# A change to a kernel

A Trainium2 kernel in raw Bass. Each change is traced through the code before it is run; then its result is given, and at the end why.

## The inputs

From the reference program:

~~~python
D_MODEL = 1024
BATCH = 1
SEQ = 256
DEPTH = 2
D_MIX = D_MODEL
DIFF_WIDTH = D_MIX // 2
DSA_WIDTH = D_MIX - DIFF_WIDTH
DIFF_HEADS = 4
DIFF_V_DIM = DIFF_WIDTH // DIFF_HEADS
DIFF_QK_DIM = DIFF_V_DIM // 2
DSA_HEADS = 4
DSA_HEAD_DIM = DSA_WIDTH // DSA_HEADS
IDX_HEADS = 8
IDX_DIM = 64
INDEX_TOPK = 256
ROPE_THETA = 500000.0
ROPE_FRACTION = 4
Q_BLOCK = 128
NORM_EPS = 1e-6
SUBLN_EPS = 1e-5
LN_EPS = 1e-6
SPLIT_SIZES = (
    DIFF_WIDTH, DIFF_WIDTH, DIFF_WIDTH, DIFF_WIDTH,
    DSA_WIDTH, DSA_WIDTH, DSA_WIDTH, DSA_WIDTH,
    IDX_HEADS * IDX_DIM, IDX_DIM, IDX_HEADS,
)
N_IN = sum(SPLIT_SIZES)
SPLIT_OFFSETS = [int(o) for o in np.cumsum(SPLIT_SIZES)[:-1]]
kernel_name = 'hybrid_diffattn_dsa_parallel_heads'
_drawn_inputs = setup_inputs
def setup_inputs(seed: int = 0) -> dict:
    key = jax.random.key(seed)
    ks = jax.random.split(key, 14)
    nrm = jax.random.normal
    f32 = jnp.float32
    return {
        'x': nrm(ks[0], (BATCH, SEQ, D_MODEL), f32),
        'positions': jnp.arange(SEQ, dtype=jnp.int32),
        'pre_norm_w': 1.0 + 0.02 * nrm(ks[1], (DEPTH, D_MODEL), f32),
        'post_norm_w': 1.0 + 0.02 * nrm(ks[2], (DEPTH, D_MODEL), f32),
        'w_in': nrm(ks[3], (DEPTH, D_MODEL, N_IN), f32) * D_MODEL ** -0.5,
        'w_out': nrm(ks[4], (DEPTH, D_MIX, D_MODEL), f32) * D_MIX ** -0.5,
        'lambda_q1': 0.1 * nrm(ks[5], (DEPTH, DIFF_QK_DIM), f32),
        'lambda_k1': 0.1 * nrm(ks[6], (DEPTH, DIFF_QK_DIM), f32),
        'lambda_q2': 0.1 * nrm(ks[7], (DEPTH, DIFF_QK_DIM), f32),
        'lambda_k2': 0.1 * nrm(ks[8], (DEPTH, DIFF_QK_DIM), f32),
        'diff_subln_w': 1.0 + 0.02 * nrm(ks[9], (DEPTH, DIFF_V_DIM), f32),
        'idx_k_norm_w': 1.0 + 0.02 * nrm(ks[10], (DEPTH, IDX_DIM), f32),
        'idx_k_norm_b': 0.02 * nrm(ks[11], (DEPTH, IDX_DIM), f32),
    }
def setup_inputs(seed=0):
    import zlib
    import numpy as np
    out = dict(_drawn_inputs(seed))
    spreads = {}
    factors = {}
    for name, (base, spread) in spreads.items():
        noise = np.random.default_rng([zlib.crc32(name.encode()), seed]).standard_normal(out[name].shape)
        drawn = base * np.exp(spread * noise) if base else spread * noise
        out[name] = __import__('jax').numpy.asarray(drawn.astype(out[name].dtype))
    for name, factor in factors.items():
        out[name] = (out[name] * factor).astype(out[name].dtype)
    return out
~~~

## The kernel

This version passes the check below. Parts that the changes do not touch are left out, as marked.

~~~python
from contextlib import ExitStack
import numpy as np
import concourse.bass as bass
from concourse import mybir
F32 = mybir.dt.float32
F32R = mybir.dt.float32r
I32 = mybir.dt.int32
ALU = mybir.AluOpType
ACT = mybir.ActivationFunctionType
AX = mybir.AxisListType
P = 128
DEPTH = 2
SEQ = 256
D_MODEL = 1024
WIDTH = 512
HEADS = 4
E = WIDTH // HEADS
# ... lines 18 to 25 left out
BLOCKS = SEQ // P
# ... lines 27 to 38 left out
IQ, MIXED, DG, SG, DQ, DK, SQ, SK, DV, SV = range(10)
PARTS = (8, 9, 3, 7, 0, 1, 4, 5, 2, 6)
TAIL_N = IDX_DIM + IDX_HEADS
CUT = (TAIL_N + WIDTH) // 2
# ... lines 43 to 52 left out
    return ([(0, 0), (0, 1), (1, 0), (1, 1)] if layer == 0 else [(0, 0), (1, 0), (0, 1), (1, 1)]) + REST
def place(layer, chunk, b):
    return order(layer).index((chunk, b))
HD = DIFF_QK // ROPE_FRACTION // 2
HS = E // ROPE_FRACTION // 2
NF = HD + HS
PRE_N = FREQ_AT + NF
XT_N = PRE_N + KT * SEQ
ROW = dict(lq1=DIFF_QK, lk1=DIFF_QK, lq2=DIFF_QK, lk2=DIFF_QK, ik_w=IDX_DIM, ik_b=IDX_DIM,
           post=D_MODEL, lam_init=1, one_minus=1)
AT = {}
# ... lines 64 to 73 stand in the diff
S_USES = 15
SCORES_IN_O = (2, 3, 8, 9)
SCORES_IN_S = tuple(j for j in range(S_USES) if j not in SCORES_IN_O)
class Count:
    def __init__(self, sem, per_layer, before=0):
        self.sem, self.per_layer, self.before = sem, per_layer, before
    def at(self, layer, n):
        return layer * self.per_layer + (self.before + n)
def build_trunk(nc, x, x_t, rows, w_in, w_out, scratch, out):
    ctx = ExitStack()
    with ctx:
# ... lines 85 to 90 left out
        def count(name, per_layer, before=0):
            return Count(sem(name), per_layer, before)
# ... lines 93 to 101 left out
        nat = sb("nat", [P, 2, BLOCKS, WIDTH])
        v_diff = sb("v_diff", [P, BLOCKS, WIDTH])
# ... lines 104 to 106 left out
        iqT = sb("iqT", [P, BLOCKS * HEADS * P])
        ikT = sb("ikT", [P, SEQ])
        dqT = sb("dqT", [P, BLOCKS * HEADS * P])
        dkT = sb("dkT", [P, HEADS, SEQ])
        sqT = sb("sqT", [P, BLOCKS * HEADS * P])
        skT = iqT[:, :].rearrange("p (f s) -> p f s", f=HEADS)
        xt = sb("xt_pbuf", [P, XT_N])
        pbuf = xt[:, PRE_N:XT_N].rearrange("p (a n) -> p a n", n=WIDTH)
        pT = sb("pT", [P, 3, WIDTH])
        mixn = sb("mixn", [P, 2, WIDTH])
# ... lines 117 to 127 left out
        ms_x, rx, ry = st[:, 8:10], st[:, 10:12], st[:, 14:16]
        ms_o, ro = st[:, 16:24], st[:, 24:32]
        ep = st[:, 32:48]
        lam_s, lam_e, neg_lam = st[:, 48:50], st[:, 50:52], st[:, 52:53]
        ik_st, ik_mv, ik_r, ik_e = st[:, 56:68], st[:, 68:72], st[:, 72:74], st[:, 74:76]
        spare = st[:, 76:77]
        iw = st[:, 80:96]
        neg_max = st[:, 96:112]
        sums = st[:, 112:128]
        inv = st[:, 128:144]
        sum_sq = st[:, 144:152]
# ... lines 139 to 145 stand in the diff
        O = [pb("bank_o0", [P, WIDTH]), pb("bank_o1", [P, WIDTH])]
        def score_bank(j):
            return O[j % 2] if j in SCORES_IN_O else S[j % 2]
        Y = [A, S]
        raw_landed = [count(f"raw_landed{i}", 16 * (UNITS // RING)) for i in range(RING)]
        hi_done = count("hi_done", UNITS)
        lo_done = count("lo_done", UNITS)
        corner_landed = [sem(f"corner_landed{c}") for c in range(2)]
        corner_hi = [sem(f"corner_hi{c}") for c in range(2)]
        corner_lo = sem("corner_lo")
        tile_landed = {k: sem(f"tile_landed{k}") for k in range(1, SINGLE - 1)}
# ... lines 157 to 172 left out
        t_filled = count("t_filled", T_USES, -T_IK)
        t_drained = count("t_drained", T_USES, -T_IK)
        s_filled = count("s_filled", S_USES)
        s_freed = count("s_freed", S_USES)
        exps_done = count("exps_done", S_USES - S_DIFF0)
        idx_used = count("idx_used", S_DIFF0)
        o_filled = count("o_filled", 4)
# ... lines 180 to 185 left out
        ro_ready = count("ro_ready", 2)
        ik_var = count("ik_var", 1)
        ik_rstd = count("ik_rstd", 1)
        ik_ready = count("ik_ready", 1)
        h_hi_done = count("h_hi_done", 4, -4)
        h_lo_done = count("h_lo_done", 4, -4)
        rope_done = count("rope_done", 5)
        iq_filled, iq_copied = sem("iq_filled"), sem("iq_copied")
        iq_squares, iq_landed = sem("iq_squares"), sem("iq_landed")
        dq_squares, sq_squares = count("dq_squares", 1), count("sq_squares", 1)
        iq_put = sem("iq_put")
# ... lines 197 to 205 stand in the diff
        lam_summed = count("lam_summed", 1)
        lam_exped = count("lam_exped", 1)
        y_split = sem("y_split")
        ident_ready = sem("ident_ready")
        neg_half_ready = sem("neg_half_ready")
        causal_ready = sem("causal_ready")
        angles_ready = sem("angles_ready")
        trig_ready = sem("trig_ready")
# ... lines 214 to 220 stand in the diff
        def unit(ring, u):
            return ring[:, u % RING, :, 0:chunk_width(u)]
        def weights(layer, u):
            if u < IN_UNITS:
                width = WIDTHS[u // 2]
                k0, c0, w = u % 2 * HALF * P, sum(WIDTHS[:u // 2]), w_in
            else:
                width = WIDTH
                k0, c0, w = (u - IN_UNITS) // 2 * HALF * P, (u - IN_UNITS) % 2 * WIDTH, w_out
            return w[layer, k0:k0 + HALF * P, c0:c0 + width].rearrange("(k p) n -> p k n", p=P)
# ... lines 231 to 233 left out
        def bank_of(layer, g):
            if layer == 0 and g in (2, 3):
                return S[g - 2]
# ... lines 237 to 250 left out
        y_w = pbuf[:, :, :].rearrange("p (b a) n -> p b (a n)", b=BLOCKS)
        ik_tmp = pbuf[:, 1, 0:2 * BLOCKS * 2 * HD].rearrange("p (t b d) -> p t b d", t=2, b=BLOCKS)
        def gathered(buf, s, parts=slice(0, P), slots=BLOCKS * HEADS):
            return buf[parts, :].rearrange("p (t s) -> p s t", s=slots)[:, s, :]
        def by_column(buf):
            return buf.rearrange("p (j c s) -> p s j c", j=SQUARES, c=LANES)
        block = ctx.enter_context(nc.Block())
        @block.sync
        def _(sp):
            cuts = [0, x_at(1)] + [x_at(FIRST_TILES * q) for q in range(1, 4)] + [XT_N]
            def put(n, buf, written):
                for i in range(SQUARES):
# ... lines 263 to 274 stand in the diff
            def turned(i):
                sp.dma_start(xt[:, cuts[i]:cuts[i + 1]], x_t[:, cuts[i]:cuts[i + 1]]).then_inc(xt_landed[i], 16)
            def first_tile(k, landed):
                sp.dma_start(tile(raw, k), weights(0, 0)[:, k:k + 1, :]).then_inc(landed, 16)
            turned(0)
            turned(1)
            first_tile(1, tile_landed[1])
            turned(2)
            first_tile(2, tile_landed[2])
            first_tile(3, raw_landed[0].sem)
            turned(3)
            sp.dma_start(piece(raw, 1, 0), weights(0, 1)[:, 0:FIRST_TILES, :]).then_inc(piece_landed, 16)
            turned(4)
            sp.dma_start(piece(raw, 1, 1), weights(0, 1)[:, FIRST_TILES:HALF, :]).then_inc(raw_landed[1].sem, 16)
            for u in range(2, RING):
                sp.dma_start(unit(raw, u), weights(0, u)).then_inc(raw_landed[u].sem, 16)
            for b in range(BLOCKS):
                sp.dma_start(xres[:, b, :], x[0, b * P:(b + 1) * P, :]).then_inc(x_landed[b], 16)
            for layer in range(DEPTH):
# ... lines 294 to 315 stand in the diff
                        sp.dma_start(prm[:, :], rows[0:1, :].to_broadcast([P, ROW_N])).then_inc(prm_landed.sem, 16)
                for u in range(RING):
                    if u == 0:
                        put_probs(layer, PS0)
                    if u == 1:
                        get_probs(layer, PS0)
                    if u == 2:
                        put_probs(layer, PS1)
                        get_probs(layer, PS1)
                    if layer < DEPTH - 1:
                        sp.wait_ge(lo_done.sem, lo_done.at(layer, UNITS - RING + u + 1))
                        sp.dma_start(unit(raw, u), weights(layer + 1, u)).then_inc(raw_landed[u].sem, 16)
                if layer < DEPTH - 1:
                    sp.wait_ge(y_read.sem, y_read.at(layer, 2))
                    sp.dma_start(prm[:, :], rows[layer + 1:layer + 2, :].to_broadcast([P, ROW_N])).then_inc(prm_landed.sem, 16)
            for b in range(BLOCKS):
                cuts = LAST_CUTS if b == 1 else CUTS
                for n, part in enumerate(cuts):
                    sp.wait_ge(x_ready.sem, x_ready.at(DEPTH, 2 * b + n + 1))
                    sp.dma_start(out[0, b * P:(b + 1) * P, part], xres[:, b, part]).then_inc(out_landed, 16)
            sp.wait_ge(out_landed, 16 * (len(CUTS) + len(LAST_CUTS)))
        @block.tensor
        def _(pe):
            def turn_x(layer, b):
                for n in range(2):
                    pe.wait_ge(x_ready.sem, x_ready.at(layer, 2 * b + n + 1))
                    pe.wait_ge(t_drained.sem, t_drained.at(layer, 2 * b + n - 1))
                    for k in range(HALF):
                        at = (HALF * n + k) * P
                        mm = pe.transpose(T[n][:, k * P:(k + 1) * P], xres[:, b, at:at + P], ident[:, :])
                    mm.then_inc(t_filled.sem, 1)
            def body(layer):
                def bank_t(j):
                    if layer or j >= T_IK + 2:
                        pe.wait_ge(t_drained.sem, t_drained.at(layer, j - 1))
                    return T[j % 2]
# ... lines 352 to 360 left out
                def turn(j, parts):
                    bank = bank_t(j)
                    for n, part in enumerate(parts):
                        mm = pe.transpose(bank[:, n * P:(n + 1) * P], part, ident[:, :])
                    mm.then_inc(t_filled.sem, 1)
                def turn_nat(j, slot, rope):
                    pe.wait_ge(rope_done.sem, rope_done.at(layer, rope))
                    for n in range(2):
                        turn(j + n, [nat[:, slot, b, f * P:(f + 1) * P] for f in (2 * n, 2 * n + 1) for b in range(BLOCKS)])
# ... lines 370 to 458 left out
                def index_logits(j, b, pairs):
                    banks, n = (bank_s(j), bank_s(j + 1)), P * (b + 1)
                    for i, pair in enumerate(pairs):
                        for odd in range(2):
                            rows_h = slice(IDX_DIM * odd, IDX_DIM * (odd + 1))
                            mm = pe.matmul(banks[odd][:, i * n:(i + 1) * n], gathered(iqT, b * HEADS + pair, rows_h),
# ... lines 465 to 467 left out
                def diff_scores(j, b, heads):
                    banks, n = (bank_s(j), bank_s(j + 1)), P * (b + 1)
                    for i, h in enumerate(heads):
                        for m in range(2):
                            rows_m = slice(DIFF_QK * m, DIFF_QK * (m + 1))
                            mm = pe.matmul(banks[m][:, i * n:(i + 1) * n], gathered(dqT, b * HEADS + h, rows_m),
                                           dkT[rows_m, h, 0:n], start=True, stop=True)
                            if i == len(heads) - 1:
                                mm.then_inc(s_filled.sem, 1)
                def dsa_scores(j, b, heads):
                    bank, n = bank_s(j), P * (b + 1)
                    for i, h in enumerate(heads):
# ... lines 480 to 488 stand in the diff
                    for h, parts in enumerate(tiles):
                        for t, part in enumerate(parts):
# ... lines 491 to 498 stand in the diff
                def out_part(half, b, n):
                    x_hi, x_lo = (m_hi, m_lo) if half == 0 else (h_hi, h_lo)
                    u, tok = IN_UNITS + 2 * half + n, slice(b * P, (b + 1) * P)
                    split = layer == DEPTH - 1 and (b, n) == (1, 1)
                    pe.wait_ge(lo_done.sem, lo_done.at(layer, u + 1))
                    for j, bank in enumerate(ends if split else Y[b][n:n + 1]):
                        width = SPLIT if split else WIDTH
                        part = slice(j * width, (j + 1) * width)
                        for i, (x, w) in enumerate(((x_hi, w_hi), (x_lo, w_hi), (x_hi, w_lo))):
                            for kk in range(HALF):
# ... lines 509 to 525 left out
                if layer == 0:
                    pe.wait_ge(proj_moved.sem, proj_moved.at(layer, 4))
                    pe.wait_ge(rope_done.sem, rope_done.at(layer, 1))
                    for n in range(2):
                        for f in range(HEADS):
                            mm = pe.transpose(S[n][:, f * P:(f + 1) * P], nat[:, 0, n, f * P:(f + 1) * P], ident[:, :])
# ... lines 532 to 535 left out
                turn(T_IK, [ik2[:, b, :, :].rearrange("p t d -> p (t d)") for b in range(BLOCKS)])
                first(8)
                pe.wait_ge(t_drained.sem, t_drained.at(layer, T_IK + 1))
                if layer:
                    pe.wait_ge(iq_landed, 16)
# ... lines 541 to 550 left out
                first(11)
                second(11)
                first(12)
                second(12)
                turn_nat(T_DK, 0, 3)
                first(13)
                pe.wait_ge(t_drained.sem, t_drained.at(layer, T_DK + 2))
                pe.wait_ge(dq_landed.sem, dq_landed.at(layer, dq_landed.per_layer))
                diff_scores(6, 0, range(HEADS))
                diff_scores(8, 1, (0, 1))
                second(13)
# ... lines 562 to 593 stand in the diff
                pe.wait_ge(prob_landed[PS0].sem, prob_landed[PS0].at(layer, 16))
                values(2, 0, v_dsa, [[gathered(pT[:, 0, :], h, slots=HEADS)] for h in range(HEADS)], place(layer, SV, 0) + 1)
                pe.wait_ge(t_drained.sem, t_drained.at(layer, T_MD0 + 1))
                out_part(0, 0, 0)
                turn_mix(T_MS0, 0, 2)
                pe.wait_ge(proj_moved.sem, proj_moved.at(layer, GROUPS))
                out_part(0, 0, 1)
                pe.wait_ge(t_drained.sem, t_drained.at(layer, T_MS0 + 1))
                out_part(1, 0, 0)
                pe.wait_ge(prob_landed[PS1].sem, prob_landed[PS1].at(layer, 16))
                values(3, 1, v_dsa, [[gathered(pT[:, 1:3, :].rearrange("p s n -> p (s n)"), 2 * h + t) for t in range(2)] for h in range(HEADS)],
                       place(layer, SV, 1) + 1)
                out_part(1, 0, 1).then_inc(y_done.sem, 1)
                pe.wait_ge(t_drained.sem, t_drained.at(layer, T_MD1 + 1))
                out_part(0, 1, 0).then_inc(out_unit_used.sem, 1)
                turn_mix(T_MS1, 1, 3)
                out_part(0, 1, 1).then_inc(out_unit_used.sem, 1)
                pe.wait_ge(t_drained.sem, t_drained.at(layer, T_MS1 + 1))
# ... lines 612 to 616 left out
            for _ in range(WARM_UP):
                pe.matmul(O[0][:, 0:P], mixn[:, 0, 0:P], mixn[:, 0, 0:P], start=True, stop=True)
# ... lines 619 to 622 left out
        def _(act):
            def split_hi(layer, u):
                if u >= RING:
# ... lines 626 to 628 left out
                    else:
                        act.wait_ge(proj_done.sem, proj_done.at(layer, place(layer, v // 2, 1) + 1))
                act.wait_ge(raw_landed[u % RING].sem, raw_landed[u % RING].at(layer, 16 * (u // RING + 1)))
                act.activation(unit(w_hi, u), unit(raw, u), ACT.Copy).then_inc(hi_done.sem, 1)
            def x_hi(layer, b):
                for n in range(2):
                    j = 2 * b + n
                    act.wait_ge(t_drained.sem, t_drained.at(layer, j + 1))
                    act.activation(h_hi[:, HALF * n:HALF * (n + 1), b * P:(b + 1) * P],
                                   pT[:, j % 3, :].rearrange("p (k t) -> p k t", k=HALF), ACT.Copy).then_inc(h_hi_done.sem, 1)
            def square_x(layer, b):
# ... lines 640 to 643 left out
                act.activation(nat[:, b, :, :].rearrange("p a n -> p (a n)"), xres[:, b, :], ACT.Square,
                               accum_out=ms_x[:, b:b + 1]).then_inc(x_squared.sem, 1)
            def turned(k):
                act.activation(h_hi[:, k, :], xt[:, x_at(k):x_at(k + 1)], ACT.Copy, scale=pre[:, 0, k:k + 1]).then_inc(turned_hi, 1)
            def high(part, landed, done):
                act.wait_ge(landed, 16)
                act.activation(part(w_hi), part(raw), ACT.Copy).then_inc(done, 1)
            def body(layer):
                def move(g):
# ... lines 653 to 660 left out
                    dst = {DG: gate[:, b, 0, CUT - TAIL_N:WIDTH], SG: gate[:, b, 1, :], DV: v_diff[:, b, :],
                           SV: v_dsa[:, b, :], IQ: nat[:, 0, b, :], DQ: nat[:, 1, b, :], DK: nat[:, 0, b, :],
                           SQ: nat[:, 1, b, :], SK: nat[:, 0, b, :]}[chunk]
                    if g == place(layer, 0, b):
# ... lines 665 to 671 left out
                    root = {DQ: rd, SQ: rs}.get(chunk, rx)
                    act.activation(dst, bank[:, 0:WIDTHS[chunk]], ACT.Silu if chunk in (DG, SG) else ACT.Copy,
                                   scale=root[:, b:b + 1]).then_inc(proj_moved.sem, 1)
                def relu(j):
# ... lines 676 to 678 left out
                    act.activation(pbuf[:, j % 4, :], score_bank(j)[:, :], ACT.Relu).then_inc(s_freed.sem, 1)
                def exps(j, b, n_rows):
                    n, r = P * (b + 1), 4 * (j % 4)
                    act.wait_ge(s_freed.sem, s_freed.at(layer, j + 1))
                    for i in range(n_rows):
                        terms = pbuf[:, j % 4, i * n:(i + 1) * n]
                        ins = act.activation(terms, terms, ACT.Exp, scale=-1.0,
                                             bias=neg_max[:, r + i:r + i + 1], accum_out=sums[:, r + i:r + i + 1])
                    ins.then_inc(exps_done.sem, 1)
                def square_o(b):
                    act.wait_ge(o_filled.sem, o_filled.at(layer, b + 1))
                    for h in range(HEADS):
                        ins = act.activation(mixn[:, b, h * E:(h + 1) * E], O[b][:, h * E:(h + 1) * E], ACT.Square,
                                             accum_out=ms_o[:, HEADS * b + h:HEADS * b + h + 1])
                    ins.then_inc(o_squared.sem, 1)
                def square_y(b, n):
                    def square(bank, width, total, at=0):
                        act.activation(nat[:, b, n, at:at + width], bank[:, 0:width], ACT.Square, scale=D_MODEL ** -0.5,
                                       accum_out=total).then_inc(y_squared.sem, 1)
                    total = ep[:, 2 * b + n:2 * b + n + 1]
                    if layer == DEPTH - 1 and (b, n) == (1, 1):
                        act.wait_ge(y_split, 1)
                        square(ends[0], SPLIT, total)
                        act.wait_ge(y_done.sem, y_done.at(layer, 2))
                        square(ends[1], SPLIT, last_ms, SPLIT)
# ... lines 704 to 797 left out
            turned(0)
            high(lambda ring: corner(ring, 1), corner_landed[1], corner_hi[1])
            act.wait_ge(xt_landed[1], 16)
            turned(1)
            high(lambda ring: tile(ring, 1), tile_landed[1], tile_hi)
            act.wait_ge(xt_landed[2], 16)
            turned(2)
            high(lambda ring: tile(ring, 2), tile_landed[2], tile_hi)
            turned(3)
            high(lambda ring: tile(ring, 3), raw_landed[0].sem, hi_done.sem)
            act.wait_ge(xt_landed[3], 16)
            turned(4)
            turned(5)
            high(lambda ring: piece(ring, 1, 0), piece_landed, piece_hi)
            act.wait_ge(xt_landed[4], 16)
            turned(6)
            turned(7)
# ... lines 815 to 822 left out
        def _(dve):
# ... lines 824 to 827 left out
            def drain_x(layer, b):
                for n in range(2):
                    j = 2 * b + n
                    dve.wait_ge(t_filled.sem, t_filled.at(layer, j + 1))
# ... lines 832 to 834 left out
                    dve.tensor_tensor(pT[:, j % 3, :].rearrange("p (k t) -> p k t", k=HALF),
                                      T[j % 2][:, :].rearrange("p (k t) -> p k t", k=HALF), w, ALU.mult).then_inc(t_drained.sem, 1)
                for n in range(2):
# ... lines 838 to 840 left out
                    dve.tensor_tensor(h_lo[part], pT[:, j % 3, :].rearrange("p (k t) -> p k t", k=HALF),
                                      h_hi[part].bitcast(F32), ALU.subtract).then_inc(h_lo_done.sem, 1)
            def body(layer):
# ... lines 844 to 851 left out
                    settle()
                def drain(j, dst, scale=None):
                    dve.wait_ge(t_filled.sem, t_filled.at(layer, j + 1))
                    if scale is None:
                        ins = dve.tensor_copy(dst, T[j % 2][:, 0:dst.free_size()])
                    else:
                        ins = dve.tensor_scalar(dst, T[j % 2][:, :], scale, None, ALU.mult)
                    ins.then_inc(t_drained.sem, 1)
                def drain_pair(j, dst, scale=None):
                    for n in range(2):
# ... lines 862 to 871 stand in the diff
                    part = (slice(None), slice(0, HALF), slice(b * P, (b + 1) * P))
                    src = T[j % 2][:, :].rearrange("p (k t) -> p k t", k=HALF)
                    if weight is None:
                        link(dve.tensor_copy(dst_hi[part], src))
                        ins = dve.tensor_tensor(dst_lo[part], src, dst_hi[part].bitcast(F32), ALU.subtract)
                    else:
                        link(dve.tensor_scalar(dst_hi[part], src, weight, None, ALU.mult))
                        ins = dve.scalar_tensor_tensor(out=dst_lo[part], in0=src, scalar=weight, in1=dst_hi[part].bitcast(F32),
                                                       op0=ALU.mult, op1=ALU.subtract)
                    ins.then_inc(t_drained.sem, 1)
                def index_key():
                    dve.wait_ge(proj_moved.sem, proj_moved.at(layer, place(layer, MIXED, 1) + 1))
# ... lines 884 to 912 left out
                def index_sum(j, b, heads):
                    dve.wait_ge(s_freed.sem, s_freed.at(layer, j + 1))
                    n = P * (b + 1)
                    for i, h in enumerate(heads):
                        first = causal[:, P:SEQ] if b == 0 else causal[:, :]
                        ins = dve.scalar_tensor_tensor(out=work[b][:, :], in0=pbuf[:, j % 4, i * n:(i + 1) * n],
                                                       scalar=iw[:, IDX_HEADS * b + h:IDX_HEADS * b + h + 1],
                                                       in1=first if h == 0 else work[b][:, :], op0=ALU.mult, op1=ALU.add)
                        if i < len(heads) - 1:
                            link(ins)
                    ins.then_inc(idx_used.sem, 1)
                    dve.wait_ge(idx_used.sem, idx_used.at(layer, j + 1))
                def choose(b, rounds):
                    for _ in range(rounds):
                        link(dve.max(top8[:, :], work[b][:, :]))
                        link(dve.match_replace(work[b][:, :], top8[:, :], work[b][:, :], TAKEN))
                def mask_unchosen(b):
                    link(dve.tensor_scalar(work[b][:, :], work[b][:, :], TAKEN_ABOVE, NEG, ALU.is_gt, ALU.mult))
                    if b == 0:
# ... lines 932 to 939 stand in the diff
                                                       -1.0, -TAKEN, ALU.add, ALU.min, neg_max[:, r + i:r + i + 1])
                    ins.then_inc(s_freed.sem, 1)
                def combine(j, b, n_heads, kept_at):
                    n, r = P * (b + 1), 4 * (j % 4)
                    dve.wait_ge(exps_done.sem, exps_done.at(layer, j + 2 - S_DIFF0))
                    first, second = sums[:, r:r + n_heads], sums[:, r + 4:r + 4 + n_heads]
                    ratio, kept = inv[:, r + 4:r + 4 + n_heads], sum_sq[:, HEADS * b + kept_at:HEADS * b + kept_at + n_heads]
                    mark(dve.scalar_tensor_tensor(out=kept, in0=first, scalar=E * SUBLN_EPS, in1=first, op0=ALU.mult, op1=ALU.mult))
                    link(dve.reciprocal(ratio, second))
                    link(dve.scalar_tensor_tensor(out=ratio, in0=ratio, scalar=neg_lam, in1=first, op0=ALU.mult, op1=ALU.mult))
                    for i in range(n_heads):
                        p0 = pbuf[:, j % 4, i * n:(i + 1) * n]
                        p1 = pbuf[:, j % 4 + 1, i * n:(i + 1) * n]
                        ins = dve.scalar_tensor_tensor(out=p0, in0=p1, scalar=inv[:, r + 4 + i:r + 5 + i], in1=p0, op0=ALU.mult, op1=ALU.add)
                        if i < n_heads - 1:
                            mark(ins)
                    ins.then_inc(combined.sem, 1)
                def gated(o, scalars):
                    b, mixer = o % 2, o // 2
                    for h in range(HEADS):
                        part = slice(h * E, (h + 1) * E)
                        ins = dve.scalar_tensor_tensor(out=mixn[:, b, part], in0=O[b][:, part], scalar=scalars[h],
                                                       in1=gate[:, b, mixer, part], op0=ALU.mult, op1=ALU.mult)
                    ins.then_inc(mixn_ready.sem, 1)
                def gate_diff(b):
                    dve.wait_ge(ro_ready.sem, ro_ready.at(layer, b + 1))
                    gated(b, [ro[:, HEADS * b + h:HEADS * b + h + 1] for h in range(HEADS)])
                def gate_dsa(b):
                    for use in ((12,), (13, 14))[b]:
                        r, n = 4 * (use % 4), 4 if b == 0 else 2
                        mark(dve.reciprocal(inv[:, r:r + n], sums[:, r:r + n]))
                    settle()
                    dve.wait_ge(o_filled.sem, o_filled.at(layer, 3 + b))
                    gated(2 + b, [inv[:, (h if b == 0 else 4 * (1 + h // 2) + h % 2):][:, 0:1] for h in range(HEADS)])
                def weight_y(b):
# ... lines 975 to 978 left out
                    if layer == DEPTH - 1 and b == 1:
                        dve.wait_ge(y_squared.sem, y_squared.at(layer, 4))
                        weigh(ends[0], slice(WIDTH, WIDTH + SPLIT))
                        dve.wait_ge(y_squared.sem, y_squared.at(layer, 5))
                        ins = weigh(ends[1], slice(WIDTH + SPLIT, D_MODEL))
# ... lines 984 to 1000 left out
                lam_a, lam_b = pbuf[:, 0, 0:DIFF_QK], pbuf[:, 0, DIFF_QK:2 * DIFF_QK]
# ... lines 1002 to 1004 left out
                if layer:
                    turn_squares(0, 1, iq_squares)
                split_lo(layer, 8)
                index_key()
                if layer == 0:
                    for n in range(2):
                        dve.wait_ge(iq_filled, n + 1)
                        to = iqT[:, :].rearrange("p (t s) -> p s t", s=BLOCKS * HEADS)[:, HEADS * n:HEADS * (n + 1), :]
                        dve.tensor_copy(to, S[n][:, :].rearrange("p (s t) -> p s t", s=HEADS)).then_inc(iq_copied, 1)
                split_lo(layer, 9)
                drain(T_IK, ikT[:, :])
# ... lines 1016 to 1026 left out
                if layer:
                    dve.wait_ge(iq_put, 16 * SQUARES)
                turn_squares(1, 2, dq_squares.sem)
                choose(0, 4)
                split_lo(layer, 13)
                choose(0, 4)
                mask_unchosen(0)
                split_lo(layer, 14)
                choose(1, 1)
                drain_pair(T_DK, dkT)
                choose(1, 2)
                split_lo(layer, 15)
                mask_scores(6, 0, 4, causal[:, P:SEQ])
                mask_scores(7, 0, 4, causal[:, P:SEQ])
                choose(1, 2)
                dve.wait_ge(lam_exped.sem, lam_exped.at(layer, 1))
                link(dve.tensor_tensor(neg_lam, lam_e[:, 1:2], lam_e[:, 0:1], ALU.subtract))
                link(dve.tensor_tensor(neg_lam, neg_lam, param("lam_init"), ALU.subtract))
# ... lines 1045 to 1066 stand in the diff
                split_lo(layer, 20)
                gate_diff(0)
                split_lo(layer, 21)
                mask_scores(13, 1, 2, work[1][:, :])
                mask_scores(14, 1, 2, work[1][:, :])
                turn_probs(PS1, 14)
                dve.wait_ge(subln_ready.sem, subln_ready.at(layer, 1))
# ... lines 1074 to 1081 stand in the diff
                weight_y(0)
                residual(0)
                drain_mix(T_MS1, h_hi, h_lo, 1)
                if layer < DEPTH - 1:
                    split_lo(layer + 1, 0)
                    split_lo(layer + 1, 1)
                    drain_x(layer + 1, 0)
                weight_y(1)
                if layer < DEPTH - 1:
                    split_lo(layer + 1, 2)
                residual(1)
                assert steps[0] == DVE_STEPS, steps[0]
            dve.memset(mixn[:, 0, 0:P], 0.0).then_inc(warm_ready, 1)
# ... lines 1095 to 1102 left out
            def low(part, hi, n, done):
                dve.wait_ge(hi, n)
                dve.tensor_tensor(part(w_lo), part(raw), part(w_hi).bitcast(F32), ALU.subtract).then_inc(done, 1)
# ... lines 1106 to 1126 left out
        def _(pool):
# ... lines 1128 to 1141 left out
            def rotary_tables():
                pool.wait_ge(trig_ready, 1)
                for t, heads, half, at in ((0, IDX_HEADS, HD, 0), (2, HEADS, HS, HD)):
                    sin, cos = (trig[:, 4 + i, :].rearrange("p (b f) -> p b f", b=BLOCKS)[:, :, None, at:at + half]
                                .to_broadcast([P, BLOCKS, heads, half]) for i in range(2))
                    c, s = (tab[:, t + i, :].rearrange("p (b h d) -> p b h d", b=BLOCKS, h=heads) for i in range(2))
# ... lines 1148 to 1169 left out
            def body(layer):
# ... lines 1171 to 1175 left out
                def inverse_root(dst, src, floor, tmp, signal):
                    link(pool.tensor_tensor(tmp, src, floor, ALU.add))
                    pool.tensor_tensor(dst, tmp, neg_half[:, 0:dst.free_size()], ALU.pow).then_inc(signal.sem, 1)
                def rope(chunk, heads, half, table):
                    pool.wait_ge(proj_moved.sem, proj_moved.at(layer, place(layer, chunk, 1) + 1))
                    order = (IQ, DQ, DK, SQ, SK).index(chunk)
                    slot = order % 2
                    if order:
                        pool.wait_ge(rope_done.sem, rope_done.at(layer, order))
                    v = nat[:, slot, :, :].rearrange("p b (h d) -> p (b h) d", h=heads)
# ... lines 1186 to 1195 left out
                rope(IQ, IDX_HEADS, HD, 0)
# ... lines 1197 to 1201 left out
                rope(DQ, 2 * HEADS, HD, 0)
                rope(DK, 2 * HEADS, HD, 0)
                rope(SQ, HEADS, HS, 2)
                rope(SK, HEADS, HS, 2)
                for b in range(BLOCKS):
                    pool.wait_ge(o_squared.sem, o_squared.at(layer, b + 1))
                    part = slice(HEADS * b, HEADS * (b + 1))
                    pool.wait_ge(combined.sem, combined.at(layer, 1 + 2 * b))
# ... lines 1210 to 1239 left out
def kernel(x, positions, pre_norm_w, post_norm_w, w_in, w_out, lambda_q1, lambda_k1, lambda_q2, lambda_k2,
# ... lines 1241 to 1249 left out
    x_t = np.asarray(x).reshape(SEQ, KT, P).transpose(2, 1, 0).reshape(P, KT * SEQ)
    pos = f(np.asarray(positions).reshape(BLOCKS, P).T).view(np.float32)
    w_cols = np.concatenate([np.asarray(w_in)[:, :, p * WIDTH:min((p + 1) * WIDTH, N_IN)] for p in PARTS], axis=2)
    arrays = {
        "x": f(x), "x_t": f(np.concatenate([np.asarray(pre_norm_w).reshape(DEPTH * KT, P).T, np.asarray(diff_subln_w).T, pos,
                                                        np.broadcast_to(freqs, (P, NF)), x_t], axis=1)),
        "rows": f(np.concatenate([np.asarray(a) for a in (lambda_q1, lambda_k1, lambda_q2, lambda_k2,
                                                          idx_k_norm_w, idx_k_norm_b, post_norm_w)] + [consts], axis=1)),
        "w_in": f(w_cols), "w_out": f(w_out),
    }
# ... lines 1260 to 1266 stand in the diff
~~~

## The check

Each version is built for the chip and then run in the instruction-level simulator with its race detector on. The run must end, and the outputs must be finite and agree with the reference within bounds. A version can fail by a data race, a semaphore race, a deadlock, NaN or inf, wrong values, a read of memory that it has not written, or a refusal by the build. The simulator fills memory that was never written with NaN and refuses most reads of bytes that still belong to an earlier tile.

## Change 1, to the kernel above

~~~diff
--- before.py
+++ after.py
@@ -64,10 +64,11 @@
 for _name, _n in ROW.items():
     AT[_name] = (sum(ROW[x] for x in AT), sum(ROW[x] for x in AT) + _n)
 ROW_N = sum(ROW.values())
-T_IK, T_DK, T_PD0, T_PD1A, T_SK, T_PD1B = 4, 5, 7, 8, 9, 11
-T_MD0, T_MD1, T_MS0, T_MS1 = 12, 13, 14, 15
-T_USES = 16
-PS0, PS1 = range(3, 5)
+T_IK, T_DK, T_SK = 4, 5, 7
+T_MD0, T_MD1, T_MS0, T_MS1 = 9, 10, 11, 12
+T_USES = 13
+IQS, DQS, SQS, PD0, PD1A, PD1B, PS0, PS1 = range(8)
+SLOT = {PD0: 0, PD1A: 1, PD1B: 2, PS0: 0}
 LANES = 32
 SQUARES = P // LANES
 S_IDX, S_DIFF0, S_DIFF1, S_DSA0, S_DSA1 = 0, 6, 8, 12, 13
@@ -139,7 +140,7 @@
         subln = st[:, 152:153]
         rd, rs = st[:, 154:156], st[:, 156:158]
         squares = mixn[:, :, :].rearrange("p b n -> p (b n)")
-        prob_buf = {PS0: dkT[:, 0:2, :].rearrange("p f t -> p (f t)"), PS1: dqT[:, :]}
+        prob_buf = {PD0: mixn[:, 0, :], PD1A: nat[:, 1, 0, :], PD1B: nat[:, 1, 1, :], PS0: dkT[:, 0:2, :].rearrange("p f t -> p (f t)"), PS1: dqT[:, :]}
         A = [pb("bank_a0", [P, WIDTH]), pb("bank_a1", [P, WIDTH])]
         S = [pb("bank_s0", [P, WIDTH]), pb("bank_s1", [P, WIDTH])]
         T = [pb("bank_t0", [P, WIDTH]), pb("bank_t1", [P, WIDTH])]
@@ -197,9 +198,9 @@
         dq_put, sq_put = count("dq_put", 16 * SQUARES), count("sq_put", 16 * SQUARES)
         dq_landed, sq_landed = count("dq_landed", 16), count("sq_landed", 16)
         rq_ready = count("rq_ready", BLOCKS)
-        prob_squares = count("prob_squares", 2)
-        prob_put = {n: count(f"prob_put{n}", 16 * SQUARES) for n in range(PS0, PS1 + 1)}
-        prob_landed = {n: count(f"prob_landed{n}", 16) for n in range(PS0, PS1 + 1)}
+        prob_squares = count("prob_squares", 5)
+        prob_put = {n: count(f"prob_put{n}", 16 * SQUARES) for n in range(PD0, PS1 + 1)}
+        prob_landed = {n: count(f"prob_landed{n}", 16) for n in range(PD0, PS1 + 1)}
         subln_ready = count("subln_ready", 1)
         combined = count("combined", 3)
         mixn_ready = count("mixn_ready", 4, 2)
@@ -214,7 +215,7 @@
         pool_chain = count("pool_chain", POOL_STEPS)
         dve_chain = count("dve_chain", DVE_STEPS)
         pool_setup = sem("pool_setup")
-        ends = (S[1], T[0])
+        ends = (S[1], T[1])
         last_ms = st[:, 153:154]
         def chunk_width(u):
             return WIDTHS[u // 2] if u < IN_UNITS else WIDTH
@@ -263,12 +264,13 @@
                     to = scratch[n].rearrange("(j r) i m -> i r j m", j=SQUARES)[i]
                     sp.dma_start(to, buf[i * LANES:(i + 1) * LANES, :].rearrange("r (j m) -> r j m", j=SQUARES)).then_inc(written, 16)
             def put_probs(layer, n):
-                sp.wait_ge(prob_squares.sem, prob_squares.at(layer, n - PS0 + 1))
+                sp.wait_ge(prob_squares.sem, prob_squares.at(layer, n - PD0 + 1))
                 put(n, prob_buf[n], prob_put[n].sem)
             def get_probs(layer, n):
                 sp.wait_ge(prob_put[n].sem, prob_put[n].at(layer, 16 * SQUARES))
-                sp.wait_ge(o_filled.sem, o_filled.at(layer, 1 if n == PS0 else 2))
-                dst = pT[:, 0, :] if n == PS0 else pT[:, 1:3, :].rearrange("p s n -> p (s n)")
+                if n >= PS0:
+                    sp.wait_ge(o_filled.sem, o_filled.at(layer, 1 if n == PS0 else 2))
+                dst = pT[:, 1:3, :].rearrange("p s n -> p (s n)") if n == PS1 else pT[:, SLOT[n], :]
                 sp.dma_start(dst, scratch[n].rearrange("p i m -> p (i m)")).then_inc(prob_landed[n].sem, 16)
             def get(n, dst, landed):
                 sp.dma_start(dst[:, :], scratch[n].rearrange("p i m -> p (i m)")).then_inc(landed, 16)
@@ -294,22 +296,29 @@
                 for u in range(UNITS - RING):
                     if layer and u == 8:
                         sp.wait_ge(iq_squares, 1)
-                        put(0, squares, iq_put)
+                        put(IQS, squares, iq_put)
                     if layer and u == 9:
                         sp.wait_ge(iq_put, 16 * SQUARES)
-                        get(0, iqT, iq_landed)
+                        get(IQS, iqT, iq_landed)
                     if u == 13:
                         sp.wait_ge(dq_squares.sem, dq_squares.at(layer, 1))
-                        put(1, squares, dq_put.sem)
+                        put(DQS, squares, dq_put.sem)
                     if u == 14:
                         sp.wait_ge(dq_put.sem, dq_put.at(layer, 16 * SQUARES))
-                        get(1, dqT, dq_landed.sem)
+                        get(DQS, dqT, dq_landed.sem)
                     if u == 16:
                         sp.wait_ge(sq_squares.sem, sq_squares.at(layer, 1))
-                        put(2, squares, sq_put.sem)
+                        put(SQS, iqT, sq_put.sem)
+                        put_probs(layer, PD0)
                     if u == 17:
                         sp.wait_ge(sq_put.sem, sq_put.at(layer, 16 * SQUARES))
-                        get(2, sqT, sq_landed.sem)
+                        get(SQS, sqT, sq_landed.sem)
+                        put_probs(layer, PD1A)
+                        get_probs(layer, PD0)
+                    if u == 18:
+                        put_probs(layer, PD1B)
+                        get_probs(layer, PD1A)
+                        get_probs(layer, PD1B)
                     sp.wait_ge(lo_done.sem, lo_done.at(layer, u + 1))
                     sp.dma_start(unit(raw, u + RING), weights(layer, u + RING)).then_inc(raw_landed[u % RING].sem, 16)
                     if layer == 0 and u == 1:
@@ -480,9 +489,6 @@
                         mm = pe.matmul(bank[:, i * n:(i + 1) * n], gathered(sqT, b * HEADS + h),
                                        skT[:, h, 0:n], start=True, stop=True)
                     mm.then_inc(s_filled.sem, 1)
-                def turn_probs(j, use, b, heads):
-                    n = P * (b + 1)
-                    turn(j, [pbuf[:, use % 4, i * n + t * P:i * n + (t + 1) * P] for i in range(heads) for t in range(b + 1)])
                 def values(o, b, v, tiles, moved):
                     pe.wait_ge(proj_moved.sem, proj_moved.at(layer, moved))
                     pe.wait_ge(mixn_ready.sem, mixn_ready.at(layer, o - 1))
@@ -491,8 +497,6 @@
                             mm = pe.matmul(O[o % 2][:, h * E:(h + 1) * E], part, v[:, t, h * E:(h + 1) * E],
                                            start=(t == 0), stop=(t == len(parts) - 1))
                     mm.then_inc(o_filled.sem, 1)
-                def slot(i, n):
-                    return pT[:, i, n * P:(n + 1) * P]
                 def turn_mix(j, i, o):
                     pe.wait_ge(mixn_ready.sem, mixn_ready.at(layer, o + 1))
                     turn(j, [mixn[:, i, k * P:(k + 1) * P] for k in range(HALF)])
@@ -562,32 +566,27 @@
                 first(14)
                 second(14)
                 first(15)
-                pe.wait_ge(combined.sem, combined.at(layer, 1))
-                turn_probs(T_PD0, 6, 0, HEADS)
                 diff_scores(10, 1, (2, 3))
                 second(15)
-                pe.wait_ge(combined.sem, combined.at(layer, 2))
-                turn_probs(T_PD1A, 8, 1, 2)
                 first(16)
                 second(16)
                 turn_nat(T_SK, 0, 5)
                 first(17)
-                pe.wait_ge(combined.sem, combined.at(layer, 3))
-                turn_probs(T_PD1B, 10, 1, 2)
                 pe.wait_ge(t_drained.sem, t_drained.at(layer, T_SK + 2))
                 pe.wait_ge(sq_landed.sem, sq_landed.at(layer, sq_landed.per_layer))
                 dsa_scores(12, 0, range(HEADS))
-                pe.wait_ge(t_drained.sem, t_drained.at(layer, T_PD0 + 1))
-                values(0, 0, v_diff, [[slot(0, h)] for h in range(HEADS)], place(layer, DV, 0) + 1)
                 second(17)
                 first(18)
+                pe.wait_ge(prob_landed[PD0].sem, prob_landed[PD0].at(layer, 16))
+                values(0, 0, v_diff, [[gathered(pT[:, 0, :], h, slots=HEADS)] for h in range(HEADS)], place(layer, DV, 0) + 1)
                 dsa_scores(13, 1, (0, 1))
                 dsa_scores(14, 1, (2, 3))
-                pe.wait_ge(t_drained.sem, t_drained.at(layer, T_PD1B + 1))
-                values(1, 1, v_diff, [[slot(1 + h // 2, 2 * (h % 2) + t) for t in range(2)] for h in range(HEADS)],
-                       place(layer, DV, 1) + 1)
                 second(18)
                 turn_mix(T_MD0, 0, 0)
+                pe.wait_ge(prob_landed[PD1A].sem, prob_landed[PD1A].at(layer, 16))
+                pe.wait_ge(prob_landed[PD1B].sem, prob_landed[PD1B].at(layer, 16))
+                values(1, 1, v_diff, [[gathered(pT[:, 1 + h // 2, :], 2 * (h % 2) + t, slots=HEADS) for t in range(2)] for h in range(HEADS)],
+                       place(layer, DV, 1) + 1)
                 first(19)
                 second(19)
                 turn_mix(T_MD1, 1, 1)
@@ -862,10 +861,13 @@
                         drain(j + n, dst[:, 2 * n:2 * n + 2, :].rearrange("p f t -> p (f t)"), scale)
                 def turn_squares(slot, rope, done):
                     dve.wait_ge(rope_done.sem, rope_done.at(layer, rope))
-                    dve.transpose(by_column(squares), nat[:, slot, :, :].rearrange("p b (f j c) -> p (b f) j c", j=SQUARES, c=LANES)).then_inc(done, 1)
+                    dve.transpose(by_column(iqT[:, :] if rope == 4 else squares), nat[:, slot, :, :].rearrange("p b (f j c) -> p (b f) j c", j=SQUARES, c=LANES)).then_inc(done, 1)
                 def turn_probs(n, use):
-                    dve.wait_ge(exps_done.sem, exps_done.at(layer, use + 1 - S_DIFF0))
-                    probs = pbuf[:, 0, :] if n == PS0 else pbuf[:, 1:3, :].rearrange("p s n -> p (s n)")
+                    if n >= PS0:
+                        dve.wait_ge(exps_done.sem, exps_done.at(layer, use + 1 - S_DIFF0))
+                    else:
+                        dve.wait_ge(combined.sem, combined.at(layer, n - PD0 + 1))
+                    probs = pbuf[:, 1:3, :].rearrange("p s n -> p (s n)") if n == PS1 else pbuf[:, use % 4, :]
                     dve.transpose(by_column(prob_buf[n]), probs.rearrange("p (s j c) -> p s j c", j=SQUARES, c=LANES)).then_inc(prob_squares.sem, 1)
                 def drain_mix(j, dst_hi, dst_lo, b, weight=None):
                     dve.wait_ge(t_filled.sem, t_filled.at(layer, j + 1))
@@ -932,8 +934,8 @@
                         link(dve.tensor_tensor(work[b][:, :], work[b][:, :], causal[:, P:SEQ], ALU.min))
                 def mask_scores(j, b, n_rows, mask):
                     dve.wait_ge(s_filled.sem, s_filled.at(layer, j + 1))
-                    if j in (10, 11):
-                        dve.wait_ge(t_filled.sem, t_filled.at(layer, T_PD0 + 1))
+                    if j in (10, 12, 14):
+                        dve.wait_ge(prob_squares.sem, prob_squares.at(layer, {10: 1, 12: 2, 14: 3}[j]))
                     n, r = P * (b + 1), 4 * (j % 4)
                     for i in range(n_rows):
                         ins = dve.tensor_tensor_reduce(pbuf[:, j % 4, i * n:(i + 1) * n], score_bank(j)[:, i * n:(i + 1) * n], mask,
@@ -1045,22 +1047,24 @@
                 combine(6, 0, HEADS, 0)
                 mask_scores(8, 1, 2, causal[:, :])
                 mask_scores(9, 1, 2, causal[:, :])
+                turn_squares(1, 4, sq_squares.sem)
                 dve.wait_ge(dq_put.sem, dq_put.at(layer, 16 * SQUARES))
-                turn_squares(1, 4, sq_squares.sem)
+                turn_probs(PD0, 6)
                 split_lo(layer, 16)
                 combine(8, 1, 2, 0)
-                drain(T_PD0, pT[:, 0, :])
+                dve.wait_ge(sq_squares.sem, sq_squares.at(layer, 1))
+                turn_probs(PD1A, 8)
                 mask_scores(10, 1, 2, causal[:, :])
                 mask_scores(11, 1, 2, causal[:, :])
                 split_lo(layer, 17)
+                choose(1, 1)
+                combine(10, 1, 2, 2)
+                turn_probs(PD1B, 10)
                 choose(1, 2)
-                drain(T_PD1A, pT[:, 1, :])
-                combine(10, 1, 2, 2)
-                choose(1, 1)
                 mask_unchosen(1)
+                dve.wait_ge(sq_put.sem, sq_put.at(layer, 16 * SQUARES))
                 drain_pair(T_SK, skT)
                 split_lo(layer, 18)
-                drain(T_PD1B, pT[:, 2, :])
                 mask_scores(12, 0, 4, work[0][:, :])
                 split_lo(layer, 19)
                 turn_probs(PS0, 12)
@@ -1074,8 +1078,8 @@
                 drain_mix(T_MD0, m_hi, m_lo, 0, subln)
                 gate_diff(1)
                 split_lo(layer, 22)
+                gate_dsa(0)
                 drain_mix(T_MD1, m_hi, m_lo, 1, subln)
-                gate_dsa(0)
                 drain_mix(T_MS0, h_hi, h_lo, 0)
                 split_lo(layer, 23)
                 gate_dsa(1)
@@ -1260,7 +1264,7 @@
     nc = bacc.Bacc("TRN2", target_bir_lowering=False, num_devices=1)
     args = [nc.dram_tensor(f"in_{name}", a.shape, mybir.dt.from_np(a.dtype), kind="ExternalInput").ap() for name, a in arrays.items()]
     result = nc.dram_tensor("out", (1, SEQ, D_MODEL), F32, kind="ExternalOutput").ap()
-    scratch = [nc.dram_tensor(f"turned{i}", (P, SQUARES, (HEADS if i == PS0 else BLOCKS * HEADS) * LANES), F32).ap() for i in range(PS1 + 1)]
+    scratch = [nc.dram_tensor(f"turned{i}", (P, SQUARES, (HEADS if i in SLOT else BLOCKS * HEADS) * LANES), F32).ap() for i in range(PS1 + 1)]
     build_trunk(nc, *args, scratch, result)
     r = run_bass_kernel_spmd(nc, [{f"in_{name}": a for name, a in arrays.items()}], core_ids=[0])
     return r.results[0]["out"]
~~~

### Trace

1. The diff, hunk by hunk.
 - Constants: T uses go from 16 to 13; eight scratch indices and `SLOT`.
 - `prob_buf`: PD0 in `mixn[:,0]`, PD1A/PD1B in `nat[:,1,0]`/`nat[:,1,1]`.
 - Semaphores: `prob_squares` 5 per layer, three more put/landed pairs; `ends` becomes `(S[1], T[1])`.
 - SP: `put_probs`/`get_probs` generalised; SQS put from `iqT`; PD transfers at u = 16, 17, 18.
 - PE: three `turn_probs` removed, `values(0)` and `values(1)` later and reading through `gathered`.
 - DVE: squares at rope 4 go to `iqT`; `turn_probs` for PD; waits in `mask_scores`; three drains removed; `combine(10)`, `choose` and `gate_dsa(0)` moved.
 - Host: scratch sizes.

2. T counts. Layer 0 uses 4 (IK), 5,6 (DK), 7,8 (SK), 9,10,11,12: nine fills. With four x uses a layer has 13, equal to `T_USES`. DVE drains in that order. `bank_t(9)` takes T[1] and waits at(8), the drain of use 7. Use 10 takes T[0] and waits for use 8; use 11 waits for 9; use 12 for 10.

3. Does the odd count break the layer boundary? `turn_x` j=0 of layer 1 writes T[0] and waits at(1,-1) = 13-4-1 = 8, the drain of use 11. But use 12 is also in T[0] and needs 9, so that wait alone is too weak. The body has `pe.wait_ge(t_drained.sem, t_drained.at(layer, T_MS1 + 1))`, value 9, and no `turn_x` appears before it in the printed PE tail. Any call in lines 612 to 616 comes after it. j=1 waits 9 on T[1], and j=2 waits 10, the drain of j=0. Closed by that wait.

4. `ends[1] = T[1]`. The last half of block 1 starts in `out_part(0, 1, 1)`, after `turn_mix(T_MS1, ...)` filled T[0]. T[1] last held use 11, whose drain PE waited for before `out_part(1, 0, 0)`. DVE reads T[0] for MS1 while PE writes T[1]: different banks.

5. Squares of SQ in `iqT`. The last readers are the index logits; DVE passed `index_sum` through `s_freed`, which follows `s_filled`, so those matmuls are done. `skT` is a view of `iqT`: does the SK drain overwrite bytes still being put? `dve.wait_ge(sq_put.sem, ... 16 * SQUARES)` precedes `drain_pair(T_SK, skT)`: 64 increments from four DMAs, the full count, which the Trainium skill's DMA page says means all data landed. Closed. Layer 1's get into `iqT` follows `iq_squares`, later on DVE than all of this.

6. PD0 in `mixn[:,0]`. The DQ put reads `mixn`; DVE waits `dq_put` 64 before `turn_probs(PD0, 6)`. The next writer is ScalarE's `square_o(0)`, after `o_filled` 1, which follows `prob_landed[PD0]`, hence the put. `square_o(1)` writes `mixn[:,1]` after `o_filled` 2, ordered after `dq_put` through DVE and the PD transfers.

7. PD1A and PD1B in `nat[:,1]`. DVE's own transpose reads that slot at rope 4; `dve.wait_ge(sq_squares.sem, ...)` precedes the first write. Rope 5 (SK) works in slot 0, and so does `turn_nat(T_SK, 0, 5)`. The next writers of slot 1 are `square_y(1, n)` and `square_x`, after output matmuls that follow `prob_landed[PD1A]` and `[PD1B]`. Closed.

8. `pbuf` slots. Use 6→2, 7→3, 8→0, 9→1, 10→2, 11→3, 12→0, 13→1, 14→2. Mask 10 waits `prob_squares` 1 (PD0 read slot 2); mask 11 follows it, and PD0 had waited `combined` 1, so slot 3's reader is done. Mask 12 waits 2 (PD1A, slot 0; `combined` 2 frees slot 1 for use 13). Mask 14 waits 3 (PD1B, slot 2). DVE increments in the order PD0, PD1A, PD1B, PS0, PS1 = 1..5, which is `n - PD0 + 1`. Per layer 5 matches.

9. Layout. `by_column` on 512 columns gives j·128 + c·4 + s. The put regroups (j m) with m = 128; scratch for `i in SLOT` is HEADS·LANES = 128 wide, for PS1 256. After the get, column t·4 + s holds token t of slot s; `gathered(..., slots=HEADS)` picks s. Use 8 holds row i at i·256 + t·128, s = 2i+t; `values(1)` asks `2 * (h % 2) + t` in `pT[:, 1 + h // 2, :]`. Correct. The scratch list has PS1+1 = 8 entries for indices 0 to 7.

10. `pT` writes. The PD gets lack an `o_filled` wait. Earlier readers in layer 1 are `x_hi` and DVE's `h_lo`, ahead of the squares, and `values(2)`/`values(3)` of layer 0, ahead of `drain_x`. PS0 waits `o_filled` 1 and PS1 waits 2, so the new values are read first.

11. O banks. Scores 8 and 9 lie in O[0] and O[1]. `values(0)` follows `prob_landed[PD0]`, from a transpose issued after masks 8 and 9 in DVE's FIFO. Its `mixn_ready` wait, 4·layer+1, is unchanged and the gating order is 0,1,2,3 as before.

12. Deadlock on SP. UNITS = 20 + 4 = 24; the RING line is left out. u = 18 needs RING ≤ 5. Each ring slot is 4·512·4 = 8 KiB in raw, w_hi and w_lo, so 24 KiB; with six slots 144 KiB would go to rings, hard to fit beside the roughly 90 KiB or more of other buffers. A smaller ring is expected. Trips: u=16 needs DVE up to PD0, then `lo_done` 17; DVE gives both in that order. u=17 needs PD1A, before split 17. u=18 needs PD1B, before split 18. DVE's `sq_put` wait needs only u=16's put. PS0 comes after split 19.

13. Deadlock on PE. `values(0)` now follows `first(18)`, which needs splits of unit 18; DVE reaches `split_lo(18)` after the SK drain, filled by PE earlier. `values(1)` follows `turn_mix(T_MD0)`, needing `gate_diff(0)`, which needs `split_lo(20)`, exps 12 and `o_squared` 1, none from `values(1)` in the printed lines. ScalarE's order is left out (704 to 797): a `square_o(1)` ahead of `split_hi(20)` or exps 12 would close a cycle. The printed lines do not show one.

14. `gate_dsa(0)` before the MD1 drain: it waits `o_filled` 3. `values(2)` needs `gate_diff(0)`, PS0 and `turn_mix(T_MD1)`, whose bank wait is the drain of use 8. No dependence on the MD1 drain. It writes `mixn[:,0]` after DVE saw MD0 filled, so PE has read it.

15. `DVE_STEPS`: the removed drains call neither `link` nor `mark`; combines and choose rounds keep their number (2+1 against 1+2). The transposes are fp32 in SBUF, as for PS0. Six more semaphores is a small growth.

16. Weighing. No fault was found in data, counts or layout. The riskiest access is `turn_x` into T[0] after the odd use count, closed by the `T_MS1 + 1` wait. What remains is ScalarE's unseen order against the later `values` calls. The forecast is a pass.

Verdict before the run: it passes the check (chance of passing: 80 in 100).

### Result

The version passed the check. It also gave the right result on a Trainium2 chip.

## Why change 1 passed

A near version failed with a data race:

~~~text
PsumBankConflict: PSUM bank conflict (core 0): DVE READ(bank_t0) and the earlier PE WRITE(bank_t0) both use PSUM bank 4, partitions 0-31, and nothing orders them: the earlier instruction is PE instruction #1365 and engine DVE is only synchronized with PE instructions through #1349.
Prior Instruction I-2064 :  PE Matmult out=[dt.float32@bank_t0_set:[[512, 128], [1, 256]]] in=[dt.float32r@w_hi_set+3840:[[8192, 128], [1, 256]], dt.float32r@m_hi_set+896:[[1024, 128], [1, 128]]] start_tensor_calc=False stop_tensor_calc=False tile_size=(128, 128) tile_position=(0, 0) 
[cut]
~~~

From that version to this one:

~~~diff
--- before.py
+++ after.py
@@ -216,5 +216,5 @@
         dve_chain = count("dve_chain", DVE_STEPS)
         pool_setup = sem("pool_setup")
-        ends = (S[1], T[0])
+        ends = (S[1], T[1])
         last_ms = st[:, 153:154]
         def chunk_width(u):
~~~

The change renumbers the T uses, so `T_MS1` moves from 15 to 12 and its bank `T[j % 2]` flips from `T[1]` to `T[0]`. The last output half, `out_part(0, 1, 1)`, starts right after `turn_mix(T_MS1, 1, 3)` with no wait for that drain, and its second piece goes to `ends[1]`. DVE may still be reading `T_MS1` in `drain_mix(T_MS1, h_hi, h_lo, 1)`.

`ends = (S[1], T[1])` keeps the two in different banks. `T[1]` last held use 11 (`T_MS0`), and PE waits `t_drained.at(layer, T_MS0 + 1)` before `out_part(1, 0, 0)`.

The near version differs only in `T[0]`. Its message names both sides: a DVE read of `bank_t0` and a PE matmul into `bank_t0`, 256 columns wide, reading `m_hi_set`. That is likely the split `out_part(0, 1, 1)` against the `T_MS1` drain. DVE is synchronized with PE only through #1349; the matmul is #1365. In the kernel before the change, use 15 sat in `T[1]` and `T[0]` was free.

The rule comes from the message and the Trainium skill's PSUM page: two engines may not use one bank and quadrant unordered. That page makes it a hardware error on trn2; the near version on a chip is not run.

The trace in hindsight. The deciding step is 4: it names the bank of `T_MS1`, the last use of `T[1]` and the wait that freed it. Step 16 instead ranks `turn_x` into `T[0]` as riskiest; the near version's failure was at the place step 4 closed.



Step 12 rested on a guess for RING. The message's `w_hi` row of 8192 elements, over 4·512 per slot, gives 4, so the SP loop runs u = 0 to 19 and reaches u = 18. Steps 12 and 13 also rested on left-out lines: `first`, `second` and ScalarE's order. The pass settles the doubt about a deadlock through `square_o(1)` for the simulator, and the chip run ended with the right result.

To carry over. When a change renumbers uses of a pair of alternating PSUM banks, recompute each use's parity and check every fixed reference to one of those banks against the last use still being drained when it is written.
